# A change to a kernel

A Trainium2 kernel in raw Bass. Each change is traced through the code before it is run; then its result is given, and at the end why.

## The inputs

From the reference program:

~~~python
D_MODEL = 1024
BATCH = 1
SEQ = 256
DEPTH = 2
HEAD_DIM = 64
BRANCH_WIDTH = D_MODEL
N_BRANCH = 3
SSM_INNER = BRANCH_WIDTH
SSM_HEAD_DIM = 64
SSM_HEADS = SSM_INNER // SSM_HEAD_DIM
SSM_GROUPS = 4
SSM_HEADS_PER_GROUP = SSM_HEADS // SSM_GROUPS
SSM_STATE = 128
SSM_CONV_DIM = SSM_INNER + 2 * SSM_GROUPS * SSM_STATE
CONV_WIDTH = 4
SSD_CHUNK = 128
SWA_HEADS = BRANCH_WIDTH // HEAD_DIM
SWA_KV_HEADS = 4
SWA_GROUP = SWA_HEADS // SWA_KV_HEADS
SWA_WINDOW = 128
SWA_BLOCK = 128
FOX_HEADS = BRANCH_WIDTH // HEAD_DIM
FOX_BLOCK = 128
ROPE_THETA = 10000.0
NORM_EPS = 1e-6
IN_SIZES = (SSM_CONV_DIM, SSM_INNER, SSM_HEADS,
            SWA_HEADS * HEAD_DIM, SWA_KV_HEADS * HEAD_DIM, SWA_KV_HEADS * HEAD_DIM, BRANCH_WIDTH,
            FOX_HEADS * HEAD_DIM, FOX_HEADS * HEAD_DIM, FOX_HEADS * HEAD_DIM, FOX_HEADS, BRANCH_WIDTH,
            N_BRANCH * D_MODEL)
N_IN = sum(IN_SIZES)
DEPTH_2 = 1
MEM_LEN = 256
SSM_WIDTH = 512
SSM_GROUP = 16
SSM_STATE_2 = 64
def setup_inputs(seed=0):
    out = dict(first_inputs(seed))
    for name, value in second_inputs(seed + 1).items():
        if name != "x":
            out[name + "_2"] = value
    return out
def setup_inputs(seed=0):
    import zlib
    import numpy as np
    out = dict(_drawn_inputs(seed))
    spreads = {}
    factors = {'sinks': 3.731,
     'g_mem_2': 8.0,
     'lam_re_2': 64.0,
     'log_dt_2': 173.504,
     'c_im_2': 28.816,
     'g_q_2': 26.126,
     'g_k_2': 35.378,
     'g_qm_2': 6.594,
     'g_km_2': 7.961,
     'b_group_2': 52.976,
     'b_expert_2': 36.951,
     'lam_im_2': 8.0,
     'b_re_2': 8.0,
     'b_im_2': 8.0,
     'c_re_2': 8.0,
     'w_glu_2': 4.385,
     'g_ffn_2': 6.909}
    for name, (base, spread) in spreads.items():
        noise = np.random.default_rng([zlib.crc32(name.encode()), seed]).standard_normal(out[name].shape)
        drawn = base * np.exp(spread * noise) if base else spread * noise
        out[name] = __import__('jax').numpy.asarray(drawn.astype(out[name].dtype))
    for name, factor in factors.items():
        out[name] = (out[name] * factor).astype(out[name].dtype)
    return out
~~~

## The kernel

This version passes the check below. Parts that the changes do not touch are left out, as marked.

~~~python
from contextlib import ExitStack
from dataclasses import dataclass
import itertools
import numpy as np
import concourse.bass as bass
from concourse import mybir
F32 = mybir.dt.float32
F32R = mybir.dt.float32r
BF16 = mybir.dt.bfloat16
I32 = mybir.dt.int32
ALU = mybir.AluOpType
ACT = mybir.ActivationFunctionType
AX = mybir.AxisListType.X
ADD, SUB, MUL, MAX, MIN = ALU.add, ALU.subtract, ALU.mult, ALU.max, ALU.min
P = 128
D = 1024
S = 256
T = S // P
KD = D // P
TURNS = 0.15915494309189535
ROUND = 12582912.0
PI, HALF_PI = 3.1415925, 1.5707963267948966
TWO_PI = (6.28125, 0.0019350051879882812, 3.019916050561733e-07)
LATER, STRUCK = 1e37, -1e38
LAYERS = 2
AHEAD = 3
PK = 2
CH = 512
EPS = 1e-6
NEG = -1e30
XBC, ZA, DT, KV, ZB = 0, 2048, 3072, 4112, 4624
NARROW = 32
QB, CQ, CK, CV, CF, CZ, GATES = 3088, 5648, 6672, 7696, 8720, 8736, 9760
N_IN = GATES + 3 * D
HEADS, HD = 16, 64
KVH = 4
GROUPS, RPG = 4, 4
CONV_W = 4
U2, Q2, KVI2, QM2, GATES2 = 0, 512, 1024, 1476, 1988
N_IN2 = GATES2 + 3 * D
SG, SH, SN = 32, 16, 64
ST = SG * SN // P
# ... lines 43 to 54 stand in the diff
LOAD = [RANKS.index(r) for r in BLOCK_RANK]
SLOTS = 2 * S
SLOT_QUARTERS = SLOTS // 256
LAST_START = [SLOTS - n for n in ROWS]
SKIP = 1048576.0
MAMBA = [2, 2, 2, 2, 1] * 2 + [1, 3, 1, 1, 1] + [1] * 9 + [1, 1, 1]
WINDOW = [3, 1, 3, 1, 1, 1] + [1] * 18 + [1]
FORGET = [1, 1] + [1] * 18 + [1]
PREPARE = [3, 3, 6, 12]
FIRST, NEXT = [1, 4, 4], [22, 2]
BRIDGE = [6, 3, 2, 1]
BRAID = [("S", 3), ("S", 3), ("S", 2), ("S", 0), ("C", 5), ("C", 0), ("S", 1), ("C", 0), ("C", 7), ("S", 1), ("C", 1), ("C", 1), ("C", 0),
         ("S", 2), ("C", 0), ("C", 1), ("M", 2), ("C", 0), ("C", 1), ("S", 2), ("C", 0), ("C", 1), ("C", 0), ("M", 1), ("S", 1),
         ("M", 1), ("S", 0), ("M", 1), ("M", 1), ("M", 1), ("S", 0), ("M", 1), ("M", 0)]
UNITS, UNITS_DSA, UNITS_MEM = ([(t, h) for t in range(T) for h in range(0, n, 2)] for n in (HEADS, 8, 4))
def weave(main, side, n_main, shares, head=1):
    total, due, given = sum(shares), 0, head
    for _ in range(head):
        next(main)
    for share in shares:
        next(side)
# ... lines 76 to 96 left out
class Awaited:
    def __init__(self):
        self.n = {}
    def __call__(self, sem, by=1):
        self.n[sem.name] = self.n.get(sem.name, 0) + by
        return self.n[sem.name]
class Own:
    def __init__(self, engine, sem):
        self.engine, self.sem, self.n = engine, sem, {}
        self.last = None
    def did(self, inst, sem=None, value=None):
        sem = self.sem if sem is None else sem
        if value is None:
            value = self.n.get(sem.name, 0) + 1
        self.n[sem.name] = value
        inst.then_inc(sem, 1)
        self.last = (sem, value)
    def prev(self):
        sem, value = self.last
        self.engine.wait_ge(sem, value)
# ... lines 117 to 155 left out
def build(nc, d, out):
    ctx = ExitStack()
    with ctx:
# ... lines 159 to 162 left out
        def over_tile(name, cols, tile, skip=0, dt=F32R):
            return nc.alloc_sbuf_tensor_at(name, [P, cols], dt, offset=starts[tile] + 4 * skip)
# ... lines 165 to 185 left out
        y_a_ready, rope_ready, lf_ready, merged_ready, rot_ready, sel_ready, y_dsa_done, heads_ready, v_ready, states_ready, gelu_ready, y_ssm_done = (
            sem(n) for n in ("y_a_ready", "rope_ready", "lf_ready", "merged_ready", "rot_ready", "sel_ready", "y_dsa_done", "heads_ready",
# ... lines 188 to 194 left out
        in_gain, ht_hi_made, ht_lo_made, mask_ready, slots_ready = (sem(n) for n in ("in_gain", "ht_hi_made", "ht_lo_made", "mask_ready", "slots_ready"))
        router_ready, gained_made, token_factor, in_counting = (sem(n) for n in ("router_ready", "gained_made", "token_factor", "in_counting"))
        order_in, order_ready, in_blocks, silu_made, hid_done = (sem(n) for n in ("order_in", "order_ready", "in_blocks", "hidden_silu", "hid_done"))
# ... lines 198 to 206 left out
        R = [sb(f"r{i}", T * D) for i in range(11)]
        w_raw = sb("w_raw", 6 * PK * CH)
        w_halves = [(sb(f"w_hi{i}", PK * CH, F32R), sb(f"w_lo{i}", PK * CH, F32R)) for i in range(4)]
        bias_rows = [sb(f"bias{i}", CH) for i in range(2)]
# ... lines 211 to 231 left out
        x3, m3 = tok(x_t[:, :]), tok(merged[:, :])
        hT = tuple(by_k(a[:, :], KD) for a in (h_hi, h_lo))
        yT = tuple(by_k(a[:, :], KD) for a in (y_hi, y_lo))
        h_flat, y_flat = (over_tile(n + "_all", KD * S, n + "_hi", 0, F32) for n in ("h", "y"))
        h_all, y_all = by_k(h_flat[:, :], KD), by_k(y_flat[:, :], KD)
        spare = [over_tile(f"spare{i}", T * D, f"w_hi{i}", 0, F32) for i in range(4)] + [over_tile(f"spare_{n}", T * D, n, 0, F32) for n in ("h_lo", "y_lo")]
# ... lines 238 to 283 left out
        def cols_of(tag, w, c0, n, dst3, dcol, kind="plain", scale=None, lhs=hT, whole=False):
            got = []
            for o in range(0, n, CH):
                m = min(CH, n - o)
                got.append(Chunk((tag, o // CH), lhs, w[:, c0 + o:c0 + o + m], KD, m, kind,
# ... lines 289 to 302 left out
        def out_of(tag, w, ready, whole=False, scale=None):
# ... lines 304 to 307 left out
            return [Chunk((tag, i), yk, w[:, n0:n0 + CH], KD, CH, "residual", split=sp if i == 0 else None, needs=sp, whole=whole, three=whole,
                          dst=lambda t, n0=n0: x3[:, t, n0:n0 + CH]) for i, n0 in enumerate(range(0, D, CH))]
# ... lines 310 to 334 left out
        gates_raw = merged[:, 0:LAYERS * G]
        gates_half = [over_tile(f"gates_{n}", LAYERS * G, "merged", (i + 1) * P)[:, :] for i, n in enumerate(("hi", "lo"))]
        bias_halves = [over_tile(f"bias_halves{i}", CH, f"bias{i}")[0:3, :] for i in range(2)]
        L = []
        for l in range(LAYERS):
            w, wp, gb, g0, c = d["w_in"][l], d["w_proj"][l], d["gate_rows"], l * 3 * D, COLS1[l]
            e = {}
            e["h"] = split(("h", l), x3, hT, KD, col0=c["norm"])
# ... lines 343 to 356 left out
            e["last"] = mix(2, "yc", y_c, heads=("c", l)) + out_of(("out", l), d["w_out"][l], (merged_ready, 8 * (l + 1)))
            L.append(e)
        w2 = d["w_in_2"]
        kmv = tok(R[4][:, :])
        u3 = tok(R[5][:, 0:D])
        qk = tok(R[6][:, :])
# ... lines 363 to 365 left out
        uT, ysT = by_k(spare[0][:, 0:D], 4), by_k(spare[0][:, D:2 * D], 4)
        v_at = [(spare[i][:, 0:D], spare[i][:, D:2 * D]) for i in (1, 2)]
        grown = [by_k(spare[3][:, i * D:(i + 1) * D], 4) for i in range(2)]
        valid, later = ([y_flat[:, (2 * i + t) * S:(2 * i + t + 1) * S] for t in range(T)] for i in range(2))
        weighed = [merged[:, t * D:(t + 1) * D] for t in range(T)]
        side_tmp, gelu_tmp = y_flat[:, D:2 * D], spare[1][:, 0:D]
        def quarter_mats(k):
            return [spare[5 - k % 2][:, j * CH:(j + 1) * CH].rearrange("p (i c) -> p i c", i=4) for j in range(4)]
# ... lines 374 to 376 left out
        e2["kmv"] = cols_of("kmv", d["w_mem_kv"], 0, 2 * CH, kmv, 0, lhs=mem_pair)
        for c in e2["kmv"]:
# ... lines 379 to 394 left out
        u2, q2, kvi2, qm2 = (cols_of(n, w2, c0, c, dst, o, **of_h) for n, c0, c, dst, o in
                             (("u2", U2, CH, u3, 0), ("q2", Q2, CH, qk, 0), ("kvi", KVI2, QM2 - KVI2, qk, CH), ("qm", QM2, CH, qm3, 0)))
# ... lines 397 to 401 left out
        e2["last"] = products_m + out_of("out2", d["w_out_2"], (merged_ready, 8 * LAYERS + 8), whole=True, scale=0.5)
# ... lines 403 to 406 left out
                return
            for k0 in range(0, c.n_k, PK):
                pieces.append((c.src[k0 * P:(k0 + PK) * P, :].rearrange("(k p) n -> p k n", p=P), c.n, PK))
        def n_pieces(chunks):
            return sum(c.n_k // c.pk for c in chunks)
        for l in range(LAYERS):
            for stage in ("first", "mamba", "window", "forget", "last"):
                for c in L[l][stage]:
                    add_pieces(c)
        in_halves = list(range(len(pieces)))
        for stage in ("kmv", "u", "side", "state", "last"):
            for c in e2[stage]:
                at_piece = len(pieces)
                add_pieces(c)
                if c.three:
                    in_halves += range(at_piece, len(pieces))
        nth_half = {n: i + 1 for i, n in enumerate(in_halves)}
        first_late = in_halves[-2 * KD // PK]
        def first_step(x):
            return 0 if x == 0 else 6 * x - 2
        def step_of(x, kind, j):
# ... lines 428 to 435 stand in the diff
        for x in range(BLOCKS):
            for kind in ("gate", "up", "down"):
                for j in range(2):
                    last_use[load_of(x, kind, j)] = step_of(x, kind, j)
        ended = sorted(last_use, key=last_use.get)
        place_of, nth_in, load_before = {}, {}, {}
        for q in range(6 * EXP):
            place_of[q], nth_in[q] = q, 0
            if q >= len(PLACES):
                load_before[q] = ended[q - len(PLACES)]
                assert load_before[q] < q
                place_of[q], nth_in[q] = place_of[load_before[q]], nth_in[load_before[q]] + 1
        ht = [tok(over_tile(f"ht_{n}", T * D, f"r{2 + i}")[:, :]) for i, n in enumerate(("hi", "lo"))]
        xs = by_k(over_tile("xs", KD * SLOTS, "r4", 0, F32)[:, :], KD)
        windows = [by_k(over_tile(f"window{i}", KD * P, "r2", i * D, F32)[:, :], KD) for i in range(2)]
        def stationary(x):
            return xs[:, :, 0:P] if x == 0 else windows[x % 2][:, :, 0:ROWS[x]]
        def apart(ap, k):
            return ap.rearrange("p (c k) -> p k c", k=k)
        gate_rows = [R[1][:, i * FF:(i + 1) * FF] for i in range(2)]
        up_rows = [over_tile(f"up_rows{i}", FF, "r1", D + i * FF, F32)[:, :] for i in range(2)]
# ... lines 457 to 463 left out
        own_rows = [[PLACES[place_of[q]][:, 0:D], PLACES[place_of[q]][:, D:2 * D]] for q in (last_scattered - 2, last_scattered - 1)]
# ... lines 465 to 469 left out
        slots = over_tile("slots", T * SLOTS, "scratch0")[:, :].rearrange("p (t s) -> p t s", t=T)
        router = by_k(R[1][:, 0:KD * (NGRP + EXP)], KD)
        gain_row = R[1][:, D:2 * D]
        block_lane, block_part, block_ways = (bias_rows[1][:, i * BLOCKS:(i + 1) * BLOCKS] for i in range(3))
        block_rank, block_skip, block_last = (bias_rows[0][:, i * BLOCKS:(i + 1) * BLOCKS] for i in range(3))
        count, offset = bias_rows[0][:, 116:148], bias_rows[0][:, 148:180]
        chosen_bf = nc.alloc_sbuf_tensor_at("chosen", [P, 2 * T * EXP], BF16, offset=starts["bias0"] + 4 * 240)
        chosen, second = (chosen_bf[:, i * T * EXP:(i + 1) * T * EXP] for i in range(2))
        upto_bf, ones_bf = selmask[:, 0:P], selmask[:, P:2 * P]
        both = chosen_bf[:, :].rearrange("p (c e) -> p c e", c=2)
        place = bias_rows[0][:, 368:432]
        key = bias_rows[0][:, 432:464]
        placed = bias_rows[1][:, 116:244].rearrange("p (c e) -> p c e", c=2)
        position = bias_rows[1][:, 244:248]
        start_f, before, beyond = (bias_rows[1][:, 248 + 38 * i:248 + 38 * i + BLOCKS] for i in range(3))
        key_col, rank_col, count_col, offset_col = (bias_rows[1][0:EXP, 442 + i:443 + i] for i in range(4))
        expert_i = bias_rows[1][:, 464:464 + BLOCKS].bitcast(I32)
        offset_all, count_all = (bias_rows[0][:, c:c + BLOCKS] for c in (304, 180))
        order_cols = scratch[2][0:EXP, 0:EXP + 3 * BLOCKS]
        ahead, ahead_count = scratch[2][0:EXP, 160:192], scratch[2][0:EXP, 192:224]
# ... lines 490 to 495 stand in the diff
            half, t = QUARTERS[q]
            return [by_k(a[:, t, :], KD)[:, :, half * 64:(half + 1) * 64] for a in ht], apart(gained[:, t, half * CH:(half + 1) * CH], KD)
        def halves(n):
            hi, lo = w_halves[(n if n < first_late else n - first_late + 1) % 4]
            _, cols, k = pieces[n]
            return tuple(a[:, 0:k * cols].rearrange("p (k n) -> p k n", k=k) for a in (hi, lo))
        def raw_of(n):
            c = (n % 6) * PK * CH
            _, cols, k = pieces[n]
            return w_raw[:, c:c + k * cols].rearrange("p (k n) -> p k n", k=k)
        acc, used_at, last_pv = {}, {}, {}
        uses = [0] * 8
        block = ctx.enter_context(nc.Block())
        def width_of(s):
            return min(4, s.n_k)
        def groups_of(s):
            w = width_of(s)
            for g in range(T * s.n_k // w):
                t, k = (g % T, w * (g // T)) if s.by_columns else divmod(g * w, s.n_k)
                yield g, tuple(a[:, k:k + w, t * P:(t + 1) * P] for a in s.pair), k
        @block.tensor
        def tensor_program(e):
# ... lines 518 to 521 left out
            def take(ring, key):
# ... lines 523 to 526 left out
                acc[key] = (b, uses[b])
                return b, banks[b]
            def await_drained(key):
                b, n = acc[key]
                e.wait_ge(drained[b], n)
            def transposes(key, blocks, width=4, first=0):
                for g, b0 in enumerate(range(0, len(blocks), width), first):
                    b, bank = take(work, key + (g,))
# ... lines 535 to 826 left out
            def sparse():
# ... lines 828 to 846 left out
                yield from attention("dsa", UNITS_DSA, 8, HD, lambda t: S, products, (masks,), lambda h, b: qk[:, b, 576:640],
                                     [R[9][:, 0:CH], R[9][:, CH:2 * CH]], [R[9][:, 2 * CH:3 * CH], R[9][:, 3 * CH:4 * CH]])
            def memory():
# ... lines 850 to 852 left out
                transposes(("kTm",), blocks_of(kmv[:, :, 0:CH], 4))
# ... lines 854 to 857 left out
                yield from attention("mem", UNITS_MEM, 4, 128, lambda t: S, products, (), lambda h, b: kmv[:, b, CH + h * 128:CH + (h + 1) * 128],
# ... lines 859 to 900 left out
            def turn_quarter(q):
                half, t = QUARTERS[q]
                await_drained((("out2", half), t))
                transposes(("split", "ffn"), [x3[:, t, k * P:(k + 1) * P] for k in range(4 * half, 4 * half + 4)], 4, q)
# ... lines 905 to 925 left out
            def moe():
# ... lines 927 to 930 left out
                e.wait_ge(mask_ready, 1)
# ... lines 932 to 959 left out
                def landed(x, kind, j):
                    q = load_of(x, kind, j)
                    e.wait_ge(in_moe[place_of[q]], 16 * (nth_in[q] + 1))
                    return PLACES[place_of[q]]
                def inner(x, kind, j):
                    n, ways = ROWS[x], WAYS[x]
                    if j == 0:
                        take(gate_up, (kind, x))
                    bank = banks[acc[kind, x][0]]
                    raw = landed(x, kind, j)
# ... lines 970 to 1022 left out
                def weighted(w, t, n, bank):
                    part = slice(n * P // 2, (n + 1) * P // 2)
# ... lines 1025 to 1036 left out
            for l in range(LAYERS):
# ... lines 1038 to 1043 left out
                if l < LAYERS - 1:
# ... lines 1045 to 1048 left out
            run(dense(e2["kmv"]))
# ... lines 1050 to 1057 left out
        def vector_program(v):
# ... lines 1059 to 1061 left out
            def await_full(key):
                b, n = acc[key]
                v.wait_ge(full[b], n)
                return b, n, banks[b]
            def await_drained(key):
                b, n = acc[key]
                v.wait_ge(drained[b], n)
            def tt(out_, a, b, op, sem=None, value=None):
                o.did(v.tensor_tensor(out_, a, b, op), sem, value)
            def ts(out_, a, s1, s2, op0, op1=None, sem=None, value=None):
                o.did(v.tensor_scalar(out_, a, s1, s2, op0) if op1 is None else v.tensor_scalar(out_, a, s1, s2, op0, op1), sem, value)
            def stt(out_, a, s1, b, op0, op1, sem=None, value=None):
                o.did(v.scalar_tensor_tensor(out_, a, s1, b, op0, op1), sem, value)
# ... lines 1075 to 1121 left out
            def do_split(s):
# ... lines 1123 to 1129 left out
                if s.col0 is None:
                    for g, (hi, lo), k in groups:
# ... lines 1132 to 1135 left out
                        else:
                            stt(lo, by_k(bank[:, 0:w * P], w), s.scale, hi.bitcast(F32), MUL, SUB, drained[b], n)
# ... lines 1138 to 1149 left out
            def evict(c, tiles):
                for t in tiles if c.out != "turned" else ():
                    if c.out == "silu":
# ... lines 1153 to 1156 left out
                        stt(c.dst(t), e_t[:, 0:c.n], 1.0, bank[:, 0:c.n], ADD, MUL, drained[b], n)
                    elif c.out == "branch" and c.whole:
# ... lines 1159 to 1161 left out
                        if c.first:
                            stt(c.dst(t), g, 1.0, bank[:, :], ADD, MUL, drained[b], n)
                        else:
                            stt(g, g, 1.0, bank[:, :], ADD, MUL, drained[b], n)
                            o.prev()
                            tt(c.dst(t), c.dst(t), g, ADD, merged_ready)
                    elif c.out == "branch":
                        await_drained(((c.name[0], "gate", c.name[2]), t))
                        b, n, bank = await_full((c.name, t))
                        if c.first:
                            stt(c.dst(t), scratch[2 + t][:, :], 1.0, bank[:, :], ADD, MUL, drained[b], n)
                        else:
                            stt(scratch[2 + t][:, :], scratch[2 + t][:, :], 1.0, bank[:, :], ADD, MUL, drained[b], n)
                            o.prev()
                            tt(c.dst(t), c.dst(t), scratch[2 + t][:, :], ADD, merged_ready)
                    elif c.out == "residual":
# ... lines 1178 to 1180 left out
                        else:
                            stt(c.dst(t), bank[:, :], 0.5, c.dst(t), MUL, ADD, drained[b], n)
# ... lines 1183 to 1203 left out
            def log1p_exp_neg_abs(r, x, z, q):
                stt(r, x, -1.0, x, MUL, MAX, abs_made)
# ... lines 1206 to 1215 left out
                for n in (15, 13, 11, 9, 7, 5, 3):
                    o.prev()
                    stt(q, q, 1.0 / n, z, ADD, MUL)
                o.prev()
                stt(q, q, 1.0, r, ADD, MUL)
# ... lines 1221 to 1223 left out
            def mamba(l):
# ... lines 1225 to 1230 left out
                for half in range(2):
                    await_drained(("raw", l, half, 3))
                    for w in (3, 0, 1, 2):
                        made = []
                        for k in range(KD):
# ... lines 1236 to 1240 left out
                            else:
                                sh = 3 - w
                                v.wait_ge(*tap[k])
                                stt(y[:, sh:S], u[:, 0:S - sh], wcol, y[:, sh:S], MUL, ADD, conv_made if (w, k) == (2, KD - 1) else None)
# ... lines 1245 to 1248 left out
                    stt(R[half][:, :], R[3 + half][:, :], 1.0, R[half][:, :], ADD, MUL, conv_ready)
# ... lines 1250 to 1256 left out
                stt(dt, dtr, 0.0, dt, MAX, ADD)
                o.prev()
                v.wait_ge(a_made, l + 1)
                stt(adt, dt, -1.0, na.unsqueeze(1).to_broadcast([P, T, 16]), MUL, MUL, adt_ready)
# ... lines 1261 to 1315 left out
                for t in range(T):
                    stt(y_a[:, t, :], y_a[:, t, :], row_h[:, t:t + 1], za[:, t, :], MUL, MUL, ya_made if t else None)
# ... lines 1318 to 1340 left out
            def attention(tag, units, heads, dv, keys_of, y3, stats_of, sink=None, gated=False):
# ... lines 1342 to 1344 left out
                for i in range(len(units) + 2):
# ... lines 1346 to 1359 left out
                    if i >= 2:
                        t, h0 = units[i - 2]
                        for j in range(2):
                            g = (t, (h0 + j) // per_bank)
                            filled[g] = filled.get(g, 0) + 1
# ... lines 1365 to 1396 left out
            def window(l):
# ... lines 1398 to 1409 left out
                stt(lf, fr_, 0.0, lf, MIN, SUB)
# ... lines 1411 to 1417 left out
            def forget(l):
                v.wait_ge(cum_made, l + 1)
                b, n, bank = await_full(("cum", l))
                for r0 in (32, 96):
                    lo = cum[r0:r0 + 32, :]
                    stt(lo, bank[r0:r0 + 32, 0:S], -1.0, lo.bitcast(F32), MUL, SUB, *((drained[b], n) if r0 == 96 else ()))
# ... lines 1424 to 1428 left out
            def sin_cos(x, n, tmp):
# ... lines 1430 to 1432 left out
                for part in TWO_PI:
                    o.prev()
                    stt(x, n, -part, x, MUL, ADD)
# ... lines 1436 to 1438 left out
                stt(tmp, x, -1.0, x, MUL, MAX)
# ... lines 1440 to 1490 left out
            def turns():
# ... lines 1492 to 1500 left out
                stt(tht, thn, 16.0, tht, MUL, SUB)
                steps = index_row[:, 0:16].unsqueeze(1).to_broadcast([P, ST, 16])
# ... lines 1503 to 1508 left out
                stt(first, whole, ROUND, first, SUB, SUB)
# ... lines 1510 to 1513 left out
            def table_sums(half):
                a16, b1 = (by_k(R[8][:, 0:512], 2 * ST)[:, i * ST + 8 * half:i * ST + 8 * half + 8, :] for i in range(2))
                turn, whole = (R[i + half][:, :] for i in (2, 0))
                for i in range(2):
                    part = slice(4 * i, 4 * i + 4)
# ... lines 1519 to 1524 left out
            def table_turns(half):
                turn, whole = (R[i + half][:, :] for i in (2, 0))
                for i in range(2):
                    cols = slice(i * D, (i + 1) * D)
                    stt(turn[:, cols], whole[:, cols], ROUND, turn[:, cols], SUB, SUB, turns_made)
# ... lines 1530 to 1537 left out
            def sparse():
# ... lines 1539 to 1545 left out
                x9 = heads(qk, 9)
# ... lines 1547 to 1553 left out
                tt(heads(qk, 8), heads(qk, 8), g_q.unsqueeze(1).unsqueeze(1).to_broadcast([P, T, 8, HD]), MUL)
                tt(qk[:, :, CH:CH + HD], qk[:, :, CH:CH + HD], g_k.unsqueeze(1).to_broadcast([P, T, HD]), MUL)
# ... lines 1556 to 1559 left out
                src, dst, t15 = (heads(a, 15) for a in (qk, rot, tok(R[9][:, :])))
# ... lines 1561 to 1575 left out
                for t in range(T):
                    isc = R[9][:, 0:S]
                    wi, top = wi_all[:, 4 * t:4 * t + 4], top8[:, 8 * t:8 * t + 8]
                    ts(wi, qk[:, t, 960:964], 4 ** -0.5 * HD ** -0.5, None, MUL)
                    so_far = later[t]
                    for par in range(2):
                        await_drained(("isc", t, par))
                        for j in range(2):
                            h = 2 * j + par
                            o.prev()
                            stt(isc, weighed[t][:, h * S:(h + 1) * S], wi[:, h:h + 1], so_far, MUL, ADD)
# ... lines 1587 to 1593 left out
                    stt(isc, isc, STRUCK, valid[t], ALU.is_equal, MUL)
# ... lines 1595 to 1598 left out
            def memory():
                ts(g_qm, g_qm, 128 ** -0.5, None, MUL)
                o.prev()
                await_drained((("kmv", 1), 1))
                await_drained((("qm", 0), 1))
                ss, r, tmp = mem_stats
                sides = [(qm3, g_qm), (kmv[:, :, 0:CH], g_km)]
# ... lines 1606 to 1624 left out
            def ssm():
# ... lines 1626 to 1629 left out
                def unit(u):
                    k, j2 = divmod(u, 2)
                    sl = slice(2 * j2, 2 * j2 + 2)
# ... lines 1633 to 1663 left out
                def skip(k):
                    b, n, bank = await_full(("ys", k))
                    dcol = small_cols[:, COLS2["d_skip"] + k:COLS2["d_skip"] + k + 1]
                    stt(ysT[:, k, :], uT[:, k, :], dcol, bank[:, 0:S], MUL, ADD, drained[b], n)
                await_drained(("uT", 1))
                yield
                for u in range(8):
                    unit(u)
                    if u >= 2 and u % 2 == 0:
                        skip(u // 2 - 1)
                    yield
                skip(3)
                yf, g1 = spare[0][:, D:2 * D], gelu_tmp
# ... lines 1677 to 1692 left out
                yield
            def first_of_highest(x, m, top, hot, key):
                order = consts[:, 1056:1056 + m].unsqueeze(1).to_broadcast([P, T, m])
                o.did(v.tensor_reduce(top, x, AX, MAX))
                o.prev()
                tt(hot, x, bc(top, m), ALU.is_equal)
                o.prev()
                tt(hot, hot, order, MUL)
                o.prev()
                o.did(v.tensor_reduce(key, hot, AX, MAX))
                o.prev()
                tt(hot, hot, bc(key, m), ALU.is_equal)
                o.prev()
            def gain_quarter(q):
                half, t = QUARTERS[q]
                await_drained((("out2", half), t))
                cols = slice(half * CH, (half + 1) * CH)
                tt(gained[:, t, cols], x3[:, t, cols], gain_row[:, cols], MUL, gained_made)
            def bridge():
                yield
                v.wait_ge(in_router, 32)
# ... lines 1714 to 1719 stand in the diff
                gain_quarter(1)
                yield
                gain_quarter(2)
                yield
            def route():
                lg3, le3 = tok(lg), tok(le)
                gain_quarter(3)
                b, n, bank = await_full(("split", "ffn", 3))
                o.did(v.tensor_copy(h_all[:, 4:8, P:2 * P], by_k(bank[:, :], 4)), drained[b], n)
                r = rms_factor()
                ts(row_r, r, 1.0, None, MUL, sem=token_factor)
                b, n, bank = await_full(("router",))
                lv = bank[:, 0:T * (NGRP + EXP)].rearrange("p (t n) -> p t n", t=T)
                for t in range(T):
                    stt(lg3[:, t, :], lv[:, t, 0:NGRP], r[:, t:t + 1], b_grp, MUL, ADD)
                    stt(le3[:, t, :], lv[:, t, NGRP:NGRP + EXP], r[:, t:t + 1], b_exp, MUL, ADD, *((drained[b], n) if t == T - 1 else ()))
                o.prev()
                g_hot3 = tok(g_hot)
                first_of_highest(lg3, NGRP, g_gate, g_hot3, key_g)
                ep3, c4 = tok(ep), by_group.rearrange("p (t g b) -> p t b g", t=T, g=NGRP)
                tt(by_group.rearrange("p (a b) -> p a b", b=EPG), le.rearrange("p (a b) -> p a b", b=EPG), bc(g_hot, EPG), MUL)
                o.prev()
                o.did(v.tensor_reduce(ep3, c4, AX, ADD))
                o.prev()
                h1, h2 = tok(hot1), tok(hot2)
                first_of_highest(ep3, EPG, top1, h1, key_1)
                stt(ep, hot1, STRUCK, ep, MUL, ADD)
                o.prev()
                first_of_highest(ep3, EPG, top2, h2, key_2)
                def over_groups(dst, mask):
                    for t in range(T):
                        tt(dst[:, t * EXP:(t + 1) * EXP].rearrange("p (g b) -> p g b", g=NGRP), mask[:, t, :].unsqueeze(1).to_broadcast([P, NGRP, EPG]),
                           bc(g_hot3[:, t, :], EPG), MUL)
                over_groups(second, h2)
                tt(hot1, hot1, hot2, ADD)
# ... lines 1755 to 1767 stand in the diff
                ts(ahead, key[0:EXP, :], key_col, None, ALU.is_gt)
                o.prev()
                o.did(v.tensor_reduce(rank_col, ahead, AX, ADD))
                tt(ahead_count, ahead, count[0:EXP, :], MUL)
                o.prev()
                o.did(v.tensor_reduce(offset_col, ahead_count, AX, ADD))
                for i, col in enumerate((lane[0:EXP, :], count_col)):
                    ts(order_cols[:, EXP + i * BLOCKS:EXP + (i + 1) * BLOCKS], block_rank[0:EXP, :], rank_col, col, ALU.is_equal, MUL, order_in)
                o.prev()
                ts(order_cols[:, 0:EXP], ident[0:EXP, 0:EXP], offset_col, None, MUL, sem=order_in)
                ts(order_cols[:, EXP + 2 * BLOCKS:EXP + 3 * BLOCKS], block_rank[0:EXP, :], rank_col, offset_col, ALU.is_equal, MUL, order_in)
                low_quarter(1)
                bo, no, by_rank = await_full(("order",))
                o.did(v.tensor_copy(expert_i, by_rank[:, EXP:EXP + BLOCKS]), order_ready)
                o.did(v.tensor_copy(offset, by_rank[:, 0:EXP]))
                o.prev()
                tt(tok(place), tok(bank[:, 0:T * EXP]), offset.unsqueeze(1).to_broadcast([P, T, EXP]), ADD, drained[b], n)
                tt(count_all, by_rank[:, EXP + BLOCKS:EXP + 2 * BLOCKS], block_skip, SUB)
                tt(offset_all, by_rank[:, EXP + 2 * BLOCKS:EXP + 3 * BLOCKS], block_skip, ADD, drained[bo], no)
                o.prev()
# ... lines 1788 to 1793 left out
            def slots_of(q):
                cols = slice(q * 256, (q + 1) * 256)
                for t in range(T):
                    ts(slots[:, t, cols], counting[:, cols], position[:, t:t + 1], None, ALU.is_equal)
                o.prev()
                for t in range(T):
                    stt(slots[:, t, cols], counting[:, cols], position[:, T + t:T + t + 1], slots[:, t, cols].bitcast(F32), ALU.is_equal, ADD,
                        slots_ready if t == T - 1 else None)
            def starts():
# ... lines 1803 to 1818 left out
                stt(row_i, before, SKIP, start_f, MUL, ADD, rows_ready)
                ts(position_i, position, -1.0, None, ADD, sem=own_rows_ready)
            def last_rows():
# ... lines 1822 to 1826 left out
                for t in range(T):
                    ts(of_last[:, t, :], places, position[:, t:t + 1], top1[:, t:t + 1], ALU.is_equal, MUL)
                    ts(of_second[:, t, :], places, position[:, T + t:T + t + 1], top2[:, t:t + 1], ALU.is_equal, MUL)
# ... lines 1830 to 1835 left out
            def low_quarter(q):
# ... lines 1837 to 1839 left out
                stt(dst[1], src, row_r[:, t:t + 1], dst[0].bitcast(F32), MUL, SUB, ht_lo_made)
# ... lines 1841 to 1858 left out
            def move_window(x):
                start = v.value_load(start_i[0:1, x:x + 1], min_val=0, max_val=LAST_START[x])
                if x >= 2:
                    v.wait_ge(m_used, step_of(x - 2, "up", 1) + 1)
                v.tensor_copy(windows[x % 2][:, :, 0:ROWS[x]], xs[:, :, bass.DynSlice(start, ROWS[x])]).then_inc(window_made, 1)
# ... lines 1864 to 1874 left out
            def hidden(x):
# ... lines 1876 to 1879 left out
                cols = slice(0, 4 * ROWS[x])
                tt(hid_t[x % 2][:, cols], gate_rows[x % 2][:, cols], hid_t[x % 2][:, cols], MUL, hid_done)
            def moe():
# ... lines 1883 to 1914 left out
                for t in range(T):
                    v.wait_ge(in_y[t], 32)
                    stt(x3[:, t, :], own_rows[t][0], top1[:, t:t + 1], x3[:, t, :], MUL, ADD)
                    o.prev()
                    stt(x3[:, t, :], own_rows[t][1], top2[:, t:t + 1], x3[:, t, :], MUL, ADD)
                o.prev()
                for t in range(T):
                    for n in range(2):
                        v.wait_ge(ends_summed, t * 2 + n + 1)
                        bank = banks[acc[("end", t, n)][0]]
                        cols = slice(n * CH, (n + 1) * CH)
                        tt(x3[:, t, cols], x3[:, t, cols], bank[:, :], ADD, x_final)
# ... lines 1927 to 1948 left out
            for l in range(LAYERS):
# ... lines 1950 to 1953 left out
                if l < LAYERS - 1:
# ... lines 1955 to 1960 left out
            for t in range(T):
                stt(x3[:, t, :], x3[:, t, :], r[:, t:t + 1], R[9][:, 0:D], MUL, MUL, scaled_made)
            feed(n_piece[0] + AHEAD + 2)
            normalize(x3, normed2)
# ... lines 1965 to 1967 left out
            run(dense(e2["kmv"]))
# ... lines 1969 to 1978 left out
        def scalar_program(a):
# ... lines 1980 to 1983 left out
            def await_full(key):
                b, n = acc[key]
                a.wait_ge(full[b], n)
                return b, banks[b]
            def await_drained(key):
                b, n = acc[key]
# ... lines 1990 to 2010 left out
            def square(src3, junk3, t, h):
                return a.activation(junk3[:, t, h * CH:(h + 1) * CH], src3[:, t, h * CH:(h + 1) * CH], ACT.Square,
                                    accum_out=nrm[0][:, 2 * t + h:2 * t + h + 1])
            def squares(src3, junk3, h):
                for t in range(T):
                    done = square(src3, junk3, t, h)
# ... lines 2017 to 2044 left out
            def evict(c, tiles):
                if c.out == "turned":
                    for key in silus[-2:]:
                        await_drained(key)
# ... lines 2049 to 2051 left out
                for t in tiles:
# ... lines 2053 to 2068 left out
                    elif c.out == "gate":
# ... lines 2070 to 2079 left out
                        else:
                            n_merged[0] += 1
                            gate_free[t] = (merged_ready, n_merged[0])
# ... lines 2083 to 2098 left out
            def copy_out(key, dst):
                b, bank = await_full(key)
                a.copy(dst, bank).then_inc(drained[b], 1)
            def copy_blocks(key, yT_, n_k):
                w = min(4, n_k)
                for g in range(T * n_k // w):
                    t, k = divmod(g * w, n_k)
                    b, bank = await_full(key + (g,))
# ... lines 2107 to 2153 left out
            def attention(tag, units, heads, dv, keys_of, p_buf, pT_buf, stats_of, sink=False):
# ... lines 2155 to 2157 left out
                for i in range(len(units) + 2):
# ... lines 2159 to 2170 left out
                    if i >= 2 and sink:
                        t, h0 = units[i - 2]
                        for j in range(2):
                            g = (t, (h0 + j) // per_bank)
                            filled[g] = filled.get(g, 0) + 1
# ... lines 2176 to 2271 left out
                a.copy(by_k(gate_rows[x % 2], 4), apart(banks[b][:, :], 4)).then_inc(drained[b], 1)
            def hidden(x):
                await_drained(("gate_t", x))
                cols = slice(0, 4 * ROWS[x])
                a.activation(gate_rows[x % 2][:, cols], gate_t[x % 2][:, cols], ACT.Silu).then_inc(silu_made, 1)
            def rows_out(x):
                a.wait_ge(m_used, step_of(x, "down", 1) + 1)
                if x >= 2:
                    a.wait_ge(scattered[x % 2], 16 * (x // 2))
                if WAYS[x] == 1:
                    for n in range(2):
                        b, _ = acc["down", x, n]
                        a.copy(y_out[x % 2][0:ROWS[x], n * CH:(n + 1) * CH], banks[b][0:ROWS[x], :]).then_inc(drained[b], 1)
                else:
                    b, _ = acc["down", x, 0]
                    a.copy(y_out[x % 2][:, 0:D // WAYS[x]], banks[b][:, 0:D // WAYS[x]]).then_inc(drained[b], 1)
            def copy_quarter(q):
                half, t = QUARTERS[q]
                b, bank = await_full(("split", "ffn", q))
                a.copy(h_all[:, 4 * half:4 * half + 4, t * P:(t + 1) * P], by_k(bank[:, :], 4)).then_inc(drained[b], 1)
            def square_quarter(q):
                half, t = QUARTERS[q]
                await_drained((("out2", half), t))
                return square(x3, qk, t, half)
            def high_quarter(q):
                half, t = QUARTERS[q]
                a.wait_ge(gained_made, q + 1)
                dst, src = quarter_of(q)
                a.mul(dst[0], src, row_r[:, t:t + 1]).then_inc(ht_hi_made, 1)
            def bridge():
                yield
                yield
                for step in (copy_quarter, square_quarter):
                    for q in range(2):
                        step(q)
                yield
                copy_quarter(2)
                square_quarter(2)
                yield
            def moe():
                square_quarter(3).then_inc(squares_summed, 1)
                a.wait_ge(token_factor, 1)
                for q in range(len(QUARTERS)):
                    high_quarter(q)
                for q in range(SLOT_QUARTERS):
                    for i in (0, 2):
                        fill(q, i)
# ... lines 2319 to 2329 left out
            def first(l):
# ... lines 2331 to 2335 left out
                if l == 0:
                    squares(x3, normed, 0)
# ... lines 2338 to 2341 left out
                squares(x3, normed, 1).then_inc(squares_summed, 1)
                a.wait_ge(factor_made, l + 1)
                yield
                if l == 0:
                    a.wait_ge(in_gates, 16 * LAYERS)
                    a.copy(gates_half[0], gates_raw).then_inc(gates_hi, 1)
                yield
            def next_norm(l):
# ... lines 2350 to 2353 left out
                squares(x3, normed, 0)
                yield
            for l in range(LAYERS):
# ... lines 2357 to 2360 left out
                if l < LAYERS - 1:
# ... lines 2362 to 2364 left out
            await_drained(((("out", LAYERS - 1), 1), 1))
            feed(n_piece[0] + AHEAD)
            rms_factor(x3, normed2)
            feed(n_piece[0] + AHEAD + 2)
            a.wait_ge(scaled_made, T)
            rms_factor(x3, normed2)
            feed(n_piece[0] + AHEAD + 4)
            run(dense(e2["kmv"]))
# ... lines 2373 to 2380 left out
        def pool_program(g):
# ... lines 2382 to 2388 left out
            def store_gates():
                g.wait_ge(gates_lo, 1)
                for i, half in enumerate((0, 0, 1)):
                    for m in range(LAYERS):
                        g.dma_start(d["gate_rows"][i:i + 1, m * 3 * D:(m + 1) * 3 * D].rearrange("a (p g) -> p (a g)", p=P), gates_half[half][:, m * G:(m + 1) * G]).then_inc(gates_stored, 16)
                g.wait_ge(gates_stored, 48 * LAYERS)
            n_bias = [0]
            def gate_biases(upto):
                every = [c for l in range(LAYERS) for c in L[l]["forget"] + L[l]["last"] if c.bias is not None]
# ... lines 2398 to 2403 left out
            def scale_quarter(k):
                c0, c1 = quarter_mats(k)[2:4]
                tmc = [r[:, :].rearrange("p (i c) -> p i c", i=4) for r in bias_rows]
# ... lines 2407 to 2425 left out
            def store_rows(x):
# ... lines 2427 to 2429 left out
                for key in (("down", x, i) for i in range(2 if ways == 1 else 1)):
                    b, n = acc[key]
                    g.wait_ge(drained[b], n)
                g.indirect_dma_start(d["y_rows"].rearrange("r (w c) -> (r w) c", w=ways), bass.IndirectOffsetOnAxis(ap=row_i[:, x:x + 1], axis=0),
                                     y_out[x % 2][:, 0:D // ways], None, bounds_check=2 * S * ways - 1, oob_is_err=False).then_inc(scattered[x % 2], 16)
            def moe():
# ... lines 2436 to 2447 left out
                for t in range(T):
                    for c in range(2):
                        g.indirect_dma_start(own_rows[t][c], None, d["y_rows"][:, :],
                                             bass.IndirectOffsetOnAxis(ap=position_i[:, c * T + t:c * T + t + 1], axis=0),
# ... lines 2452 to 2456 left out
            for l in range(LAYERS):
# ... lines 2458 to 2468 left out
        def sync_program(s):
# ... lines 2470 to 2491 left out
            def prepare():
                b, n = acc[("pv", ("c", LAYERS - 1), 1, 1)]
# ... lines 2494 to 2500 left out
            def load_parts(k, names, landed):
                mats = dict(zip(("b_re", "b_im", "c_re", "c_im"), quarter_mats(k)))
# ... lines 2503 to 2526 left out
            def load_x(half):
                for t in range(T):
                    s.dma_start(x3[:, t, half * CH:(half + 1) * CH], d["x"][t * P:(t + 1) * P, half * CH:(half + 1) * CH]).then_inc(in_x[half], 16)
# ... lines 2530 to 2536 left out
            for l in range(LAYERS):
                load_rows(l)
                if l == 0:
                    for m in range(LAYERS):
                        s.dma_start(gates_raw[:, m * G:(m + 1) * G], d["rows"][:, ROWS1[m] + 80:ROWS1[m] + 80 + 3 * D].rearrange("a (p g) -> p (a g)", p=P)).then_inc(in_gates, 16)
                run(dense(L[l]["first"] + L[l]["mamba"] + L[l]["window"] + L[l]["forget"]))
                if l < LAYERS - 1:
# ... lines 2544 to 2550 left out
            s.wait_ge(full[b], n)
            s.dma_start(R[9][:, 0:D], d["rows"][:, ROWS2["final"]:ROWS2["final"] + D].to_broadcast([P, D])).then_inc(in_final, 16)
            run(dense(e2["kmv"]))
            for k in range(2):
                load_b(k)
                load_c(k)
            run(dense(e2["u"]))
            braid(dense(e2["side"]), S=ssm(), C=idle(14), M=idle(8))
            run(dense(e2["state"]))
            def bridge():
                s.wait_ge(states_ready, 4)
                n_r = NGRP + EXP
                wr = R[1][:, 0:KD * n_r].rearrange("p (k n) -> p k n", k=KD)
                s.dma_start(wr[:, :, 0:NGRP], d["w_group"].rearrange("(k p) n -> p k n", p=P)).then_inc(in_router, 16)
                s.dma_start(wr[:, :, NGRP:n_r], d["w_expert"].rearrange("(k p) n -> p k n", p=P)).then_inc(in_router, 16)
                s.dma_start(gain_row, d["rows"][:, ROWS2["ffn"]:ROWS2["ffn"] + D].to_broadcast([P, D])).then_inc(in_gain, 16)
                s.wait_ge(y_ssm_done, 1)
                s.dma_start(counting, d["consts"][:, 1280:1280 + CH]).then_inc(in_counting, 16)
                for i in range(2):
                    s.dma_start(bias_rows[i][:, 0:3 * BLOCKS], d["consts"][:, 1280 + CH + 3 * i * BLOCKS:1280 + CH + 3 * (i + 1) * BLOCKS]).then_inc(in_blocks, 16)
                b, n = acc[("split", ("mem", 2), 1)]
# ... lines 2572 to 2583 stand in the diff
                            s.wait_ge(m_used, last_use[load_before[q]] + 1)
                        if q == len(PLACES) - 1:
# ... lines 2586 to 2591 stand in the diff
                    s.dma_start(out[t * P:(t + 1) * P, n * CH:(n + 1) * CH], x3[:, t, n * CH:(n + 1) * CH]).then_inc(stored, 16)
            s.wait_ge(stored, 32 * T)
def shape_constants():
    i = np.arange(P)
    c = np.zeros((P, 1280 + CH + 6 * BLOCKS), np.float32)
    c[:, 0:128] = np.eye(P)
    c[:, 128:256] = i[:, None] <= i[None, :]
    c[:, 256:384] = 1.0
    c[:, 384:512] = i[:, None] > i[None, :]
    c[:, 512:640] = np.where(i[:, None] >= i[None, :], 0.0, NEG)
    c[:, 640:768] = np.where(i[None, :] > i[:, None], 0.0, NEG)
    c[:, 768:896] = np.where(i[:, None] >= i[None, :], 0.0, NEG)
    pos = np.arange(S, dtype=np.float32)
    inv = (np.float32(10000.0) ** (-np.arange(0, HD, 2, dtype=np.float32) / np.float32(HD))).astype(np.float32)
    ang = pos[:, None] * inv[None, :]
    for t in range(T):
        c[:, 896 + 32 * t:928 + 32 * t] = np.cos(ang[t * P:(t + 1) * P])
        c[:, 960 + 32 * t:992 + 32 * t] = np.sin(ang[t * P:(t + 1) * P])
    c[:, 1024:1056] = 1.0 / (np.float32(10000.0) ** (np.arange(0, HD, 2, dtype=np.float32) / np.float32(HD)))
    c[:, 1056:1064] = np.arange(8, 0, -1)
    c[:, 1088:1216] = np.arange(1, P + 1)
# ... lines 2613 to 2618 left out
    c[:, 1280 + CH:1280 + CH + 3 * BLOCKS] = list(BLOCK_RANK) + list(BLOCK_SKIP) + LAST_START
# ... lines 2620 to 2622 left out
def kernel(**inputs):
# ... lines 2624 to 2633 left out
    for l in range(LAYERS):
# ... lines 2635 to 2646 left out
    for l in range(LAYERS):
# ... lines 2648 to 2670 left out
    arrays["w_narrow"] = thin.reshape(LAYERS, KD, P, NARROW).transpose(0, 2, 1, 3).reshape(LAYERS, P, KD * NARROW)
# ... lines 2672 to 2676 left out
    for n, v in arrays.items():
        v = np.ascontiguousarray(v)
        feed["in_" + n] = v
        d[n] = nc.dram_tensor("in_" + n, v.shape, mybir.dt.from_np(v.dtype), kind="ExternalInput").ap()
    d["cols_at"], d["rows_at"] = at, rat
    d["gate_rows"] = nc.dram_tensor("gate_rows", (3, LAYERS * 3 * D), F32R, kind="Internal").ap()
    d["y_rows"] = nc.dram_tensor("y_rows", (2 * S, D), F32, kind="Internal").ap()
    out = nc.dram_tensor("out_x", (S, D), F32, kind="ExternalOutput").ap()
# ... lines 2685 to 2687 left out
~~~

## The check

Each version is built for the chip and then run in the instruction-level simulator with its race detector on. The run must end, and the outputs must be finite and agree with the reference within bounds. A version can fail by a data race, a semaphore race, a deadlock, NaN or inf, wrong values, a read of memory that it has not written, or a refusal by the build. The simulator fills memory that was never written with NaN and refuses most reads of bytes that still belong to an earlier tile.

## Change 1, to the kernel above

~~~diff
--- before.py
+++ after.py
@@ -43,12 +43,16 @@
 TOPK = min(256, S // 4)
 EXP, FF = 32, 512
 NGRP, EPG = 4, 8
-RANKS = [0, 15, 16, 17, 18, 1, 19, 20, 21, 22, 2, 23, 24, 25, 3, 26, 4, 27, 5, 28, 6, 29, 7, 8, 9, 10, 11, 12, 13, 14, 30, 31]
-PARTS = {0: (0, P), 1: (0, P), 2: (0, P), 5: (0, P // 2), 6: (0, P // 2)}
+RANKS = [0, 16, 17, 18, 19, 20, 1, 21, 22, 23, 24, 2, 25, 26, 27, 3, 28, 4, 29, 8, 5, 9, 6, 10, 7, 11, 12, 13, 14, 15, 30, 31]
+PARTS = {0: (0, P), 1: (0, P), 2: (0, P), 3: (0, P), 6: (0, P // 2), 7: (0, P // 2)}
+FIRST_KEY = 65536.0
+SECOND_AT = 3
 def rows_for(rank, skip):
-    most = min(S, 2 * S // (rank + 1)) - skip
+    most = min(S, 2 * S // max(rank, 1)) - skip
     return P // 4 if most <= P // 4 and rank < EXP - 2 else P // 2 if most <= P // 2 or PARTS.get(rank, (0,))[-1] == P // 2 else P
-BLOCK_RANK, BLOCK_SKIP = zip(*((r, skip) for r in RANKS for skip in PARTS.get(r, (0,))))
+BLOCK_LIST = [(r, skip) for r in RANKS for skip in PARTS.get(r, (0,))]
+BLOCK_LIST.insert(SECOND_AT, BLOCK_LIST.pop(1))
+BLOCK_RANK, BLOCK_SKIP = zip(*BLOCK_LIST)
 BLOCKS = len(BLOCK_RANK)
 ROWS = [rows_for(r, skip) for r, skip in zip(BLOCK_RANK, BLOCK_SKIP)]
 WAYS = [P // n for n in ROWS]
@@ -428,8 +432,8 @@
             if kind == "down":
                 return first_step(x + 1) + (4 if x + 1 < BLOCKS else 0) + j
             return first_step(x) + 2 * ("gate", "up").index(kind) + j
-        PLACES = ([R[i][:, :] for i in range(7, 11)] + [spare[i][:, :] for i in (1, 2, 3, 5, 4)] + [w_raw[:, i * 2 * D:(i + 1) * 2 * D] for i in range(3)]
-                  + [spare[0][:, :], y_flat[:, :], h_flat[:, :], R[6][:, :], R[3][:, :]])
+        PLACES = ([spare[4][:, :]] + [R[i][:, :] for i in (6, 8, 9, 10, 7)] + [spare[i][:, :] for i in (1, 2, 3, 5)]
+                  + [w_raw[:, i * 2 * D:(i + 1) * 2 * D] for i in range(3)] + [spare[0][:, :], y_flat[:, :], h_flat[:, :], R[3][:, :]])
         def load_of(x, kind, j):
             return 6 * LOAD[x] + 2 * ("gate", "up", "down").index(kind) + j
         last_use = {}
@@ -490,6 +494,7 @@
         position_i = bias_rows[1][:, 362:366].bitcast(I32)
         start_i = bias_rows[1][:, 366:366 + BLOCKS].bitcast(I32)
         row_i = bias_rows[1][:, 404:404 + BLOCKS].bitcast(I32)
+        rank_key, lane_key = bias_rows[0][:, 464:496], bias_rows[0][:, 496:497]
         unit_row, lane, index_row = consts[:, 1088:1216], consts[:, 1267:1268], consts[:, 1218:1250]
         counting = consts[:, CH:2 * CH]
         def quarter_of(q):
@@ -1714,6 +1719,12 @@
                 g_ffn = small_cols[:, COLS2["g_ffn"]:COLS2["g_ffn"] + KD]
                 tt(router, router, bc(g_ffn, NGRP + EXP), MUL, router_ready)
                 o.did(v.tensor_copy(selmask[:, 0:2 * P], consts[:, P:3 * P]))
+                v.wait_ge(in_blocks, 32)
+                ts(rank_key, index_row, 0.0, FIRST_KEY, ALU.is_equal, MUL)
+                ts(lane_key, lane, 0.0, FIRST_KEY, ALU.is_equal, MUL)
+                o.prev()
+                tt(rank_key, rank_key, index_row, ADD)
+                tt(lane_key, lane_key, lane, ADD)
                 yield
                 v.wait_ge(in_gain, 16)
                 gain_quarter(0)
@@ -1755,13 +1766,13 @@
                 o.prev()
                 over_groups(chosen, h1)
                 o.prev()
-                o.did(v.tensor_copy(key, index_row), mask_ready)
+                o.did(v.tensor_copy(key, rank_key), mask_ready)
                 low_quarter(0)
                 v.wait_ge(in_blocks, 32)
                 b, n, bank = await_full(("count",))
                 total, total_col = bank[:, T * EXP:(T + 1) * EXP], bank[0:EXP, 3 * EXP:3 * EXP + 1]
                 stt(key, total, 64.0, key, MUL, ADD)
-                stt(key_col, total_col, 64.0, lane[0:EXP, :], MUL, ADD)
+                stt(key_col, total_col, 64.0, lane_key[0:EXP, :], MUL, ADD)
                 o.did(v.tensor_copy(count_col, total_col))
                 o.did(v.tensor_copy(count, total))
                 o.prev()
@@ -2572,12 +2583,9 @@
                 s.wait_ge(full[b], n)
                 yield from idle(len(BRIDGE))
             weave(dense(e2["last"]), bridge(), n_pieces(e2["last"]), BRIDGE)
-            s.wait_ge(order_ready, 1)
-            for i in range(EXP):
-                x = LOAD.index(i)
-                expert = s.value_load(expert_i[0:1, x:x + 1], min_val=0, max_val=EXP - 1)
+            def load_expert(i, expert):
                 for n, kind in enumerate(("gate", "up", "down")):
-                    source = d["w_" + kind][bass.DynSlice(expert, 1)].rearrange("e (p k) n -> p (e k n)", p=P)
+                    source = d["w_" + kind][expert].rearrange("e (p k) n -> p (e k n)", p=P)
                     for j in range(2):
                         q = 6 * i + 2 * n + j
                         if q >= len(PLACES):
@@ -2586,6 +2594,13 @@
                             b, k = acc[("xs", SLOT_QUARTERS - 1, 3)]
                             s.wait_ge(full[b], k)
                         s.dma_start(PLACES[place_of[q]], source[:, j * 2 * D:(j + 1) * 2 * D]).then_inc(in_moe[place_of[q]], 16)
+            s.wait_ge(merged_ready, 8 * LAYERS + 8)
+            load_expert(0, slice(0, 1))
+            s.wait_ge(order_ready, 1)
+            for i in range(1, EXP):
+                x = LOAD.index(i)
+                expert = s.value_load(expert_i[0:1, x:x + 1], min_val=0, max_val=EXP - 1)
+                load_expert(i, bass.DynSlice(expert, 1))
             for t in range(T):
                 for n in range(2):
                     s.wait_ge(x_final, t * 2 + n + 1)
~~~

### Trace

1. The diff, in order.
 - Hunk 1: RANKS is reordered. PARTS gains two-block entries, so BLOCKS grows. `rows_for` uses `max(rank, 1)`. The second block of rank 0 moves to index 3. FIRST_KEY is added.
 - Hunk 2: PLACES is permuted; place 0 is spare[4], and places 1 to 5 are R[6], R[8], R[9], R[10], R[7].
 - Hunk 3: `rank_key` and `lane_key` take bias0 columns 464 to 497.
 - Hunk 4: VectorE's `bridge` waits on `in_blocks` and fills both keys.
 - Hunk 5: `route` sorts with those keys.
 - Hunk 6: the loads of expert 0 are issued by the sync queue after `merged_ready` reaches 24, before `order_ready`; experts 1 to 31 keep `value_load`.

2. Block count. Old PARTS had five two-block ranks: 32 + 5 = 37 blocks. New PARTS has six: 0, 1, 2, 3, 6, 7, so 38. Do the fixed column ranges hold 38?
 - `start_f, before, beyond`: 248 + 3*38 = 362, where `position_i` starts.
 - `start_i`: 366 + 38 = 404, where `row_i` starts; 404 + 38 = 442, where `key_col` starts.
 - `expert_i`: 464 + 38 = 502, below 512.
 - In bias0, three block rows end at 114, below 116; `count_all` ends at 218, below 240; `offset_all` ends at 342, below 368.
 - `order_cols` ends at 32 + 114 = 146, below 160.
 Everything fits, with the stride of 38 met exactly.

3. Block order. BLOCK_LIST begins (0,0), (0,128), (16,0), (17,0), (18,0). `pop(1)` then `insert(3)` gives (0,0), (16,0), (17,0), (0,128), (18,0). LOAD is therefore 0, 1, 2, 0, 3. `last_use` is overwritten in rising x, so the loads of rank 0 last until block 3. `assert load_before[q] < q` needs the earliest-ended loads to come first. Load 17, the first to reuse a place, belongs to group 2, and the first to end are loads of groups 0 and 1; no violation appears. `move_window` alternates two windows by x, independent of rank. This closes on the printed arithmetic, apart from the omitted consumers.

4. Keys. `ts(rank_key, index_row, 0.0, FIRST_KEY, ALU.is_equal, MUL)` gives 65536 where the index is 0. Then `tt(rank_key, rank_key, index_row, ADD)` follows `o.prev()`. That wait covers the second `ts` by its semaphore value, and the first is counted below it on the same Own semaphore. Counts are at most 256, so 64*256 = 16384, less than 65536: expert 0 always ranks first, which is what the early load requires. All sums stay below 2^24, exact in fp32. The fill of `index_row` is left out; whether its zero marks lane 0 is not printed, but `key_col` uses `lane` in the same form.

5. Bytes of the new keys. Columns 464 to 497 of bias0 follow `key` at 432 to 464 and end before 512. The write waits for `in_blocks` 32, whose two DMAs the sync queue issues after `y_ssm_done`; those DMAs fill columns 0 to 114 only. Could that wait stall? The sync `bridge` issues them after `states_ready` and `y_ssm_done`, neither of which depends on this VectorE step as far as printed. `route` reads `rank_key` later, after many `o.prev()` waits. No failure found here.

6. The gate on the early loads. `merged_ready` rises in `tt(c.dst(t), c.dst(t), g, ADD, merged_ready)`, and in the two layers in `tt(c.dst(t), c.dst(t), scratch[2 + t][:, :], ADD, merged_ready)`, for non-first branches: two branches, two halves, two tiles make 8 a stage, and 8*2 + 8 = 24 is the last product of the third stage. Thus the products of out2's mix are merged, and the gate matmuls have ended. Place 0, spare[4], overlies h_lo; its last use, by the matmuls on `quarter_mats`, comes before the last products, so that load looks safe. R[8], R[9], R[10] and R[7] hold attention scratch or branch operands; the lines naming all their users are left out.

7. Place 1 is R[6]. Who else touches R[6]? `qk = tok(R[6][:, :])`. The sparse attention's reads of `qk` precede its products. There is a later use on ScalarE: `return square(x3, qk, t, half)` in `square_quarter`, and `square` writes `junk3[:, t, h * CH:(h + 1) * CH]`. So every quarter writes 512 squared values into R[6], and the four cover all 2048 columns.

8. When do those writes run? `square_quarter` first does `await_drained((("out2", half), t))`. Chunks of out2 carry `needs` built from `(merged_ready, 8 * LAYERS + 8)` on the transposes that feed them, so out2 banks drain only after `merged_ready` is 24. Quarters 0 to 2 run in `bridge`, quarter 3 in `moe`, with `squares_summed` after it. All lie after the point at which the sync queue is freed.

9. The load side, first trips. `load_expert(0, slice(0, 1))`: i = 0, n = 0, j = 0 gives q = 0, place 0; j = 1 gives q = 1, place 1, R[6]. `q >= len(PLACES)` is false: the list has 1 + 5 + 4 + 3 + 4 = 17 entries. `q == len(PLACES) - 1` means q = 16, also false. So `s.dma_start(PLACES[place_of[q]], ...)` writes all of R[6] with only `merged_ready` 24 before it.

10. Does anything order that DMA with the squares? Before the change R[6] stood at index 15, behind `s.wait_ge(order_ready, 1)`; `order_ready` is incremented in `route` after `rms_factor`, which presumably consumes the sums following `squares_summed`, so the squares were over. Now that wait stands after `load_expert(0, ...)`. On ScalarE, `square_quarter` waits only for drained out2 banks, not for `in_moe[1]`, and the sync queue waits for no square. The Trainium skill's DMA page says that a DMA's data is known to have landed only once the full semaphore increment has arrived. Two writers of the same bytes thus have no path between them. If the squares land last, gate half 1 of expert 0 also holds squares of x3.

11. Remaining places. Place 5, R[7], and places 2 to 4 have no later writer in the printed lines; `sum` junk of layer norms uses `normed` names. Loads 6 onward still follow `order_ready`. The static slice `d["w_gate"][0:1]` has the same shape as the DynSlice form, and PLACES are all 2*D wide.

12. Weighing. Block counts, keys and column ranges close. The certain fault is R[6]: the early weight DMA against four ScalarE Square writes, unordered on every schedule. The forecast is a race report on that buffer, ahead of any wrong output.

Verdict before the run: it fails with a data race (chance of passing: 5 in 100).

### Result

The version failed with a data race.

~~~text
RaceCondition: Single-core race (core 0)
WRITE(r6) without proper synchronization with prior op WRITE(r6) that updates in_moe1 to 16, but this WRITE only waited on in_moe1 >= 0. The prior op is SDMA packets on HWDGE queue of SP (qSPDynamicHW) engines 0,1,2,3,4,5,6,7,8,9,10,11,12,13,14,15 (#375 on engine 0).
Prior Instruction I-16188 :  SP DMACopy out=[dt.float32@r6_set:[[2048, 128], [1, 2048]]] in=[dt.float32@in_w_gate_set+2048:[[4096, 128], [1, 2048]]] queue=qSPDynamicHW mode=Copy oob_is_err=True cce_op=AluOpType.bypass single_packet=False ant_dge_precooked=True  update:S[in_moe1]+=16
Current Instruction I-14892 : ACT Activation wait:S[drained0]>=52 out=[dt.float32@r6_set:[[2048, 128], [1, 512]], dt.float32@small_set:[[1888, 128], [1, 1]]] in=[dt.float32@x_set:[[2048, 128], [1, 512]], 0, 1, 0] func=ActivationFunctionType.Square 
~~~

## Trying a fix

Step 10 found it: I-16188, load 1 into r6, raises in_moe1, while I-14892, a `square_quarter` Square, waits only on drained0 >= 52. The load must follow all squares; `token_factor` likely implies that through `rms_factor`, so R[6] goes last of the six and waits for it.

~~~diff
--- before.py
+++ after.py
@@ -433,5 +433,5 @@
                 return first_step(x + 1) + (4 if x + 1 < BLOCKS else 0) + j
             return first_step(x) + 2 * ("gate", "up").index(kind) + j
-        PLACES = ([spare[4][:, :]] + [R[i][:, :] for i in (6, 8, 9, 10, 7)] + [spare[i][:, :] for i in (1, 2, 3, 5)]
+        PLACES = ([spare[4][:, :]] + [R[i][:, :] for i in (8, 9, 10, 7, 6)] + [spare[i][:, :] for i in (1, 2, 3, 5)]
                   + [w_raw[:, i * 2 * D:(i + 1) * 2 * D] for i in range(3)] + [spare[0][:, :], y_flat[:, :], h_flat[:, :], R[3][:, :]])
         def load_of(x, kind, j):
@@ -2589,4 +2589,6 @@
                     for j in range(2):
                         q = 6 * i + 2 * n + j
+                        if q == 5:
+                            s.wait_ge(token_factor, 1)
                         if q >= len(PLACES):
                             s.wait_ge(m_used, last_use[load_before[q]] + 1)
~~~

Five loads stay behind `merged_ready` alone; load 5 into R[6] follows the fourth square and still precedes `order_ready`. VectorE reaches `token_factor` without any expert load, so no deadlock appears. The list keeps 17 places and R[3] stays at index 16. The remaining risk is a left-out user of spare[4] or R[7] to R[10] after the early gate, or of R[6] between `token_factor` and `order_ready`, hidden so far by the first report. Chance of passing: 82 in 100.

The patched version passed the check.

The run confirms that loading R[6] behind `token_factor` ends the race, the guess about the left-out `rms_factor` included; it tests neither hunk alone, and the patched version was not run on a chip. The patch cures the fault. It gives up part of the prefetch: down half 1 of expert 0 waits longer. Another mend would be to move the junk of `square_quarter` to a buffer that is free at that point and lies outside PLACES.

## Why change 1 failed

The deciding rule, from the Trainium skill's DMA page, is that a DMA's data is known to have landed only at its full semaphore increment. In the first kernel `R[6]` was index 15, and every load came after `order_ready`, which `route` raises after `rms_factor`. A chip can be harmed: a Square landing after the DMA leaves squares in expert 0's gate weights (not run).

The trace in hindsight. The forecast was right. Steps 7 to 10 decided it. Step 3 is false: "the first to end are loads of groups 0 and 1". Rank 0 returns at block 3, so group 0 lasts until then; the first to end are loads of groups 1 and 2 (blocks 1 and 2, loads 6 to 9 first). The assertion still holds, as load 17 takes over from load 6. Step 10's "presumably consumes" and step 11 on R[7] to R[10] rested on left-out lines, as did the `index_row` fill in step 4. For the simulator, the first kernel's pass settles the doubt of step 10, since there the load of `R[6]` stood behind `order_ready` without a race, and the patched version's pass settles the other two: it still loads R[7] to R[10] behind `merged_ready` alone and sorts with the new keys.

To carry over. When a prefetch is moved ahead of a wait, list every read and write of its destination buffer that the old wait kept ahead of the DMA, including unused full-size outputs of accumulating activations, and check that some chain of waits still orders each against the DMA.
